# A change to a kernel

A Trainium2 kernel in Tile for eight cores. Each change is traced through the code before it is run; then its result is given, and at the end why.

## The inputs

From the reference program:

~~~python
D_MODEL = 1024
BATCH = 1
SEQ = 512
DEPTH = 1
POOL_WINDOWS = (2, 4, 8, 16)
POOL_GROUPS = 4
POOL_W = D_MODEL // 2
POOL_GC = POOL_W // POOL_GROUPS
HEAD_DIM = 64
B_HEADS = 8
B_W = B_HEADS * HEAD_DIM
IDX_HEADS = 8
IDX_DIM = 32
DSA_TOPK = 256
C_HEADS = 8
C_KV_GROUPS = 2
C_W = C_HEADS * HEAD_DIM
KVW = C_KV_GROUPS * HEAD_DIM
CMP_LEN = 32
CMP_STRIDE = 16
SLC_LEN = 64
SLC_N = 16
WIN = 512
FORCE_BONUS = 1e4
N_BRANCH = 3
QBLK = 128
LN_EPS = 1e-5
NEG = -1e30
ALPHA = (2 * DEPTH) ** 0.25
BETA = (8 * DEPTH) ** -0.25
IN_WIDTHS = (POOL_W, POOL_W,
             B_W, HEAD_DIM, HEAD_DIM, B_W,
             IDX_HEADS * IDX_DIM, IDX_DIM, IDX_HEADS,
             C_W, KVW, KVW, KVW, KVW, KVW, KVW,
             C_HEADS * 3, C_W,
             N_BRANCH * D_MODEL)
N_IN = sum(IN_WIDTHS)
kernel_name = "hybrid_pool_dsa_nsa_deepnorm"
_drawn_inputs = setup_float32
def setup_float32(seed: int = 0) -> dict:
    key = jax.random.key(0)
    ks = jax.random.split(key, 19)
    nrm = lambda k, shape, s: jax.random.normal(k, shape, jnp.float32) * s
    L, D = DEPTH, D_MODEL
    return {
        "x": nrm(ks[0], (BATCH, SEQ, D), 1.0),
        "w_in": nrm(ks[1], (L, D, N_IN), D ** -0.5),
        "b_in": nrm(ks[2], (L, N_IN), 0.02),
        "pool_w": nrm(ks[3], (L, POOL_GROUPS, POOL_GC, POOL_GC), POOL_GC ** -0.5),
        "pool_b": nrm(ks[4], (L, POOL_GROUPS, POOL_GC), 0.02),
        "pool_scale": 1.0 + nrm(ks[5], (L, POOL_W), 0.02),
        "cmp_pos_k": nrm(ks[6], (L, CMP_LEN, HEAD_DIM), 0.1),
        "cmp_pos_v": nrm(ks[7], (L, CMP_LEN, HEAD_DIM), 0.1),
        "cmp_w1_k": nrm(ks[8], (L, CMP_LEN * HEAD_DIM, HEAD_DIM), (CMP_LEN * HEAD_DIM) ** -0.5),
        "cmp_w2_k": nrm(ks[9], (L, HEAD_DIM, HEAD_DIM), HEAD_DIM ** -0.5),
        "cmp_w1_v": nrm(ks[10], (L, CMP_LEN * HEAD_DIM, HEAD_DIM), (CMP_LEN * HEAD_DIM) ** -0.5),
        "cmp_w2_v": nrm(ks[11], (L, HEAD_DIM, HEAD_DIM), HEAD_DIM ** -0.5),
        "w_proj_a": nrm(ks[12], (L, POOL_W, D), POOL_W ** -0.5 * BETA),
        "w_proj_b": nrm(ks[13], (L, B_W, D), B_W ** -0.5 * BETA),
        "w_proj_c": nrm(ks[14], (L, C_W, D), C_W ** -0.5 * BETA),
        "w_o": nrm(ks[15], (L, D, D), D ** -0.5 * BETA),
        "ln_g": 1.0 + nrm(ks[16], (L, D), 0.02),
        "ln_b": nrm(ks[17], (L, D), 0.02),
    }
def setup_float32(seed=0):
    import zlib
    import numpy as np
    out = dict(_drawn_inputs(seed))
    spreads = {}
    factors = {'b_in': 8.0,
     'pool_b': 8.0,
     'pool_scale': 8.0,
     'cmp_pos_k': 8.0,
     'cmp_pos_v': 8.0,
     'cmp_w1_k': 8.0,
     'cmp_w2_k': 8.0,
     'cmp_w1_v': 4.354,
     'cmp_w2_v': 4.023,
     'w_proj_b': 3.043,
     'w_proj_c': 2.923,
     'ln_g': 2.86,
     'ln_b': 2.874}
    for name, (base, spread) in spreads.items():
        noise = np.random.default_rng([zlib.crc32(name.encode()), seed]).standard_normal(out[name].shape)
        drawn = base * np.exp(spread * noise) if base else spread * noise
        out[name] = __import__('jax').numpy.asarray(drawn.astype(out[name].dtype))
    for name, factor in factors.items():
        out[name] = (out[name] * factor).astype(out[name].dtype)
    return out
def setup_inputs():
    return {k: jnp.asarray(v).astype(jnp.bfloat16) for k, v in setup_float32(0).items()}
~~~

## The kernel

This version passes the check below. Parts that the changes do not touch are left out, as marked.

~~~python
import numpy as np
import ml_dtypes
import concourse.bass as bass
from concourse import mybir
F32 = mybir.dt.float32
BF = mybir.dt.bfloat16
A = mybir.AluOpType
AF = mybir.ActivationFunctionType
AX = mybir.AxisListType
GROUPS = [list(range(8))]
TK = 13
NEG = -1e30
ALPHA = 2.0 ** 0.25
RES = 4.75
SC = RES / (4.0 * ALPHA)
CE = {}
CL = {}
def _layout():
    off = 0
    for n, w in (("mb", 256), ("pat", 128), ("hm8", 8), ("hmn", 24), ("hm4", 8), ("bm16", 8)):
        CE[n] = (off, off + w)
        off += w
    CE["_"] = (0, off)
    off = 0
    for n, w in (("cm", 128), ("cmpm", 128), ("valid", 4), ("bm", 4), ("b0", 128), ("b1", 128), ("bs", 16),
                 ("pair", 128)):
        CL[n] = (off, off + w)
        off += w
    CL["_"] = (0, off)
_layout()
def _consts():
    ce = np.zeros((8, 128, CE["_"][1]), np.float32)
    cl = np.zeros((8, 128, CL["_"][1]), np.float32)
    p = np.arange(128)
    for r in range(8):
        e = {k: ce[r][:, s:t] for k, (s, t) in CE.items()}
        l = {k: cl[r][:, s:t] for k, (s, t) in CL.items()}
        pos = np.arange(512)
        tk = 128 * (pos // 128) + 8 * (pos % 16) + (pos % 128) // 16
        tie = -(2.0 ** (-120 + tk // 8)) * (1 + (tk % 8) / 8.0)
        t = 8 * np.arange(64) + r
        mb = np.where(tk[None, :] <= t[:, None], tie[None, :], NEG)
        e["mb"][:64] = mb[:, :256]
        e["mb"][64:] = mb[:, 256:]
        e["pat"][:] = (p[:, None] % 16 == p[None, :] % 16)
        for i in range(4):
            e["bm16"][:, i] = ((p % 64) // 16 == i)
        a = p % 16
        hh = p // 16
        e["hm8"][p, hh] = 1
        for n in range(3):
            e["hmn"][p, 8 * n + (hh + 4 * (n == 2)) % 8] = 1
        e["hm4"][p, p // 32] = 1
        kk = np.arange(128)
        tkd = 8 * (kk % 16) + kk // 16
        tq = 8 * a + r
        l["cm"][:] = np.where(tkd[None, :] <= tq[:, None], 0.0, NEG)
        for i in range(4):
            for n in range(32):
                ok = (n < 31) & (16 * n + 31 <= 128 * i + tq)
                l["cmpm"][:, 32 * i + n] = np.where(ok, 0.0, NEG)
            l["valid"][:, i] = (128 * i + tq >= 31)
            l["bm"][:, i] = (p // 32 == i)
        w = (2, 4, 8, 16)[r // 2]
        s_tok = tkd
        for name, base in (("b0", 0), ("b1", 1000)):
            to = tkd
            d = to[None, :] - s_tok[:, None]
            cnt = np.minimum(base + to + 1, w)
            l[name][:] = ((d >= 0) & (d < w)) / cnt[None, :] - (d == 0)
        sp = np.arange(16)
        to = 128 + 8 * (sp % 2) + sp // 2
        d = to[None, :] - s_tok[:, None]
        l["bs"][:] = ((d >= 0) & (d < w)) / float(w)
        l["pair"][:] = ((p[:, None] % 32) == (p[None, :] % 32)) / 4.0
    return ce.astype(ml_dtypes.bfloat16), cl.astype(ml_dtypes.bfloat16)
PLAN = """
post:P pz0:P kpos:A knat0:A tk0:V pbk:P knat1:A tk1:V pz1:P bks:A tk2:V kdt:G pairf:G tk3:V axi:G qsw3:P tk4:V tz:A prg:P tk5:V nms3:V ph:P
cgs:A zz:A poz:P cgb:G tk6:V exs3:A nmw3:V prh:P tk7:V cgr:A hp:A qsw2:P exw3:A cgm:G tk8:V pax0:P hallt:G nmw2:V gat:G rcs3:V nms2:V pax1:P
tk9:V exs2:A igs0:G igs3:V tk10:V dgs3:A igw3:G tk11:V exw2:A qsw1:P rcs2:V igs2:G ts3:P tk12:V axs:A pg2a:P nms1:V h1:G evs3:A topb:V
rcw3:V mg:V exs1:A ppl:P igs1:V thr0:V dgs2:A igw0:G pg2b:P dgw3:V th:A thr:V pls:A mask:V taz:G hk:V ts2:P gs2:A qd2:P rcw2:V nmw1:V tw3:P
nmd2:V evs2:A qd3:P pkc:P exw1:A igw2:V pya:P szz:V pvs2:P kcm:A exd2:A pvs3:P rcs1:V pg0a:P nmd3:V zbt:G ya:A rcw1:V igw1:G dgs1:V rcd2:V
dgw2:A ts1:P yam:V exd3:A hv:G qsw0:P pg0b:P nms0:V dgw1:A nmw0:V zat:G evs1:V exs0:A evw3:V dgd2:A pcm:P exw0:A qd0:P pvc:P rcd3:V gs0:A
nmd0:V td2:P dgd3:V qd1:P mc:V tw2:P evd2:A rcs0:V pg1a:P dgs0:V vcs:A rcw0:V exd0:A dgw0:V vcz:G evw2:A rcd0:V nmd1:V pe:A td3:P dgd0:V
pg1b:P yz0:G evd3:V exd1:A smr:V ts0:P pcb:V tw1:P gs1:A pvw3:P evw1:V pvw2:P pvd3:P evs0:A rcd1:V pvs1:P gdt:G dgd1:A tw0:P ptc:P pm0:P
ptcs:A evw0:A pvs0:P pvC:P pvd2:P td0:P pvw1:P td1:P evd0:A pvw0:P warm:A pm0x:P yc:V pvd0:P xr1:P evd1:V pm2:P yb1:V m_a:V pvd1:P pm2x:P
yb0:V pmb1:P m_c:V xr0:P mac:V pmb0:P mb1:V mT1:V o10:P mb0:V o11:P mT0:V o00:P bn1:V o01:P ar1:V ag1:V pst1:P bn0:V ~mm cp1:V ~mm ar0:V
sts1:V ~mm ag0:V n1_1:V sd1:A pst0:P rstd1:V cp0:V of1:V sts0:V n1_0:V fin1:G sd0:A rstd0:V of0:V fin0:G
"""
DBGNC=[]
class Order:
    def __init__(self):
        self.ops = {}
    def op(self, name, eng, deps, fn):
        assert name not in self.ops
        self.ops[name] = (eng, deps, fn)
    def run(self, filler):
        done = set()
        for k, item in enumerate(PLAN.split()):
            if item[0] == "~":
                filler(f"filler{k}", item[1:])
                continue
            name, e = item.split(":")
            eng, deps, fn = self.ops[name]
            assert name not in done and e in eng and all(d in done or d not in self.ops for d in deps)
            done.add(name)
            _i0 = DBGNC[0].get_next_instruction_name().split('-')[1]
            if len(eng) > 1:
                fn(e)
            else:
                fn()
            print('OPX', name, e, _i0, DBGNC[0].get_next_instruction_name().split('-')[1], flush=True)
        assert len(done) == len(self.ops)
def input_shard_spec():
    ax = ("core_a", "core_b", "hbm")
    return {
        "pool_b": (None, ("core_a", "core_b"), "hbm"),
        "pool_scale": (None, ax),
        "pool_w": (None, ("core_a", "core_b"), None, "hbm"),
    }
def kernel(tc, ins, outs):
    nc = tc.nc
    ce_np, cl_np = _consts()
    DBGNC.append(nc)
    id_d = nc.inline_tensor(np.eye(128, dtype=np.float32).astype(ml_dtypes.bfloat16), name="const_id")
    ce_d = nc.inline_tensor(ce_np, name="const_early")
    cl_d = nc.inline_tensor(cl_np, name="const_late")
    with tc.tile_pool(name="sb", bufs=1) as sb, \
            tc.tile_pool(name="rot", bufs=4) as rot, \
            tc.tile_pool(name="pmm", bufs=2, space=bass.MemoryType.PSUM) as pmm, \
            tc.tile_pool(name="ps", bufs=3, space=bass.MemoryType.PSUM) as psp, \
            tc.tile_pool(name="pt", bufs=2, space=bass.MemoryType.PSUM) as ptp, \
            tc.tile_pool(name="po", bufs=1, space=bass.MemoryType.PSUM) as pop, \
            tc.manual_schedule():
        _body(tc, ins, outs, id_d, ce_d, cl_d, sb, rot, pmm, psp, ptp, pop)
def _body(tc, ins, outs, id_d, ce_d, cl_d, sb, rot, pmm, psp, ptp, pop):
    nc = tc.nc
    x = ins["x"][0]
    w = ins["w_in"][0]
    b = ins["b_in"]
    wk = w.rearrange("(k p) c -> p k c", p=128)
    V, G, ACT, PE, SP = nc.vector, nc.gpsimd, nc.scalar, nc.tensor, nc.sync
    def mm(name):
        return pmm.tile([128, 512], F32, name=name, tag="mm")
    def T(shape, dt, name):
        return sb.tile(shape, dt, name=name)
    idt = T([128, 128], BF, "idt")
    ball = T([1, 7360], BF, "ball")
    xo_r = T([64, 1024], BF, "xo_r")
    ce = T([128, CE["_"][1]], BF, "ce")
    cl = T([128, CL["_"][1]], BF, "cl")
    wiq = T([128, 8, 256], BF, "wiq")
    wik = T([128, 8, 40], BF, "wik")
    wbk = T([128, 8, 64], BF, "wbk")
    wcg = T([128, 8, 24], BF, "wcg")
    w0 = T([128, 8, 128], BF, "w0")
    wv = T([128, 8, 40], BF, "wv")
    wq = T([128, 8, 128], BF, "wq")
    wz = T([128, 8, 128], BF, "wz")
    wax = T([128, 8, 128], BF, "wax")
    wg = T([128, 8, 384], BF, "wg")
    brow = T([1, 1024], BF, "brow")
    ident = idt[:]
    def E(n):
        return ce[:, CE[n][0]:CE[n][1]]
    def L(n):
        return cl[:, CL[n][0]:CL[n][1]]
    def cols(lo, n, per):
        return wk[:, :, lo:lo + 8 * per][:, :, bass.ds(pid * per, n)]
# ... lines 170 to 184 left out
    zeros = T([128, 64], BF, "zeros")
# ... lines 186 to 198 left out
    ACT.activation(tab[:], ones[:, 0:1], AF.Exp)
    wm = mm("wm")
    for _ in range(7):
        PE.matmul(wm[:], wsrc[:, 0:128], wsrc[:], start=True, stop=True)
# ... lines 203 to 218 left out
    with tc.collective(replica_groups=GROUPS, shared_outs=so, sems=14) as cc:
        S = cc.sems
        bcast = cc.remote_dma_broadcast_einops
        def b4(out, lo, t, xx, off, n):
            G.tensor_copy(out.rearrange("p (t c) -> p t c", t=t),
                          ball[:, lo:lo + t * xx].rearrange("p (t x) -> p t x", t=t)[:, :, bass.ds(off, n)])
# ... lines 225 to 233 left out
        xtp = ptp.tile([128, 8, 64], BF, name="xtp", tag="pt")
# ... lines 235 to 239 left out
        xj = T([128, 4, 8, 16], BF, "xj")
        ACT.activation(xj[:], xtp[:].rearrange("p k (j a) -> p j k a", j=4), AF.Copy)
        xjk = xj[:].rearrange("p j k a -> p (j k) a")
        xak = xall[:].rearrange("p j k r a -> p (j k) r a")
        def xgather(j):
            lo, hi = (0, 6, 19, 32)[j:j + 2]
            inc = bcast(xak[:, lo:hi], xjk[:, lo:hi], remote_sem=S[8 + j], repeat="R p q a -> S p q R a")
            cc.wait_inc(S[8 + j], inc, acquire=[xak[:, lo:hi]])
        xgather(0)
        pk = mm("pk")
        for k in range(8):
            for q in range(4):
# ... lines 252 to 279 left out
        for i in range(2):
            for par in range(2):
                r0 = 64 * par + 32 * i
                SP.dma_start(out=w1[r0:r0 + 16, :, 64 * i:64 * i + 64], in_=ins[names[i][0]][0].rearrange("(m t d) e -> t d m e", t=2, d=64)[par][bass.ds(dch, 16)])
        piq = mm("piq")
        for hf in range(2):
            o = piq[:, 64 * hf:64 * hf + 64]
            for k in range(8):
                PE.matmul(o, wiq[:, k, 128 * hf:128 * hf + 128], xo[:, k, :], start=(k == 0), stop=False)
            PE.matmul(o, ball[:, 2176 + 128 * hf:2304 + 128 * hf], ones[:, 0:64], start=False, stop=True)
        prs = mm("prs")
        for k in range(8):
            PE.matmul(prs[0:64, 0:8], xo[:, k, :], wik[:, k, 32:40], start=(k == 0), stop=False)
# ... lines 293 to 298 left out
        V.tensor_tensor(iwb[:], prs[0:64, None, 0:8].to_broadcast([64, 4, 8]), E("bm16")[0:64, 0:4][:, :, None].to_broadcast([64, 4, 8]), A.mult)
        prx = mm("prx")
        PE.matmul(prx[:, 0:32], E("pat")[0:64], iwb[:].rearrange("p i c -> p (i c)"), start=True, stop=True)
        iw8 = T([128, 4, 8], F32, "iw8")
# ... lines 303 to 309 left out
        def dm(ap):
            return ap.rearrange("p (r j a) -> p j r a", j=4, r=8)
        def bo(ap):
            return ap.rearrange("p (j r a) -> p j r a", j=4, r=8)
        def projk(p, wt, lo, ks):
            for k in ks:
                PE.matmul(p[:], wt[:, k, lo:lo + 128], xall[:, :, k].rearrange("p j r a -> p j (r a)"), start=(k == 0), stop=(k == 7))
        ikf = ikd[:].rearrange("p j r a -> p (j r a)")
        rel = []
        for i in range(3, -1, -1):
            n = 128 * (i + 1)
            pr = psp.tile([128, 512], F32, name=f"pr{i}", tag="s") if i % 2 else ptp.tile([128, 512], F32, name=f"pr{i}", tag="pt")
# ... lines 322 to 324 left out
            if i in (0, 3):
                ACT.activation(rl[:], pr[:, 0:n], AF.Relu)
            else:
                V.tensor_scalar(rl[:], pr[:, 0:n], 0.0, None, A.max)
            rel.insert(0, rl)
        psc = mm("psc")
        for hf in (1, 0):
            PE.matmul(psc[64 * hf:64 * hf + 64, 0:256], ident[:, 64 * hf:64 * hf + 64], E("mb"), start=True, stop=False, skip_group_check=True)
        for i in (3, 2, 0, 1):
            for hf in (1, 0):
                lo = 256 * hf
                hi = min(128 * (i + 1), lo + 256)
                if hi > lo:
                    PE.matmul(psc[64 * hf:64 * hf + 64, 0:hi - lo], selw[:, 64 * i:64 * i + 64], rel[i][:, lo:hi], start=False,
                              stop=(i == (2 if hf else 1)), skip_group_check=True)
        sc = T([128, 256], F32, "sc")
        top = T([128, 128], F32, "top")
        wa = [T([128, 256], F32, f"wa{i}") for i in range(2)]
        def topk_steps():
            cur = psc[:, 0:256]
            for j in range(16):
                V.max(top[:, 8 * j:8 * j + 8], cur)
                yield
                if j < 15:
                    V.match_replace(wa[j % 2][:], top[:, 8 * j:8 * j + 8], cur, -3e38)
                    cur = wa[j % 2][:]
                    yield
        tk = topk_steps()
        def topk(n):
            for _ in range(n):
                next(tk, None)
        topk(2)
        ACT.activation(sc[:], psc[:, 0:256], AF.Copy)
        pb = psp.tile([128, 512], F32, name="pb", tag="s")
        for t in range(6):
# ... lines 360 to 362 left out
        wm2 = psp.tile([128, 512], F32, name="wm2", tag="s")
# ... lines 364 to 366 left out
        bh = T([128, 6], F32, "bh")
        ACT.activation(bc[:, 0:6], pb[:, 0:6], AF.Copy)
        ACT.activation(bc[64:128, 6:8], pb[64:128, 6:8], AF.Copy)
        G.tensor_scalar(bh[:], bc[:, 0:6], 0.5, None, A.mult)
        bq8 = T([128, 2], F32, "bq8")
        G.tensor_scalar(bq8[:], bc[:, 0:2], 0.125, None, A.mult)
        bcs = T([128, 2], F32, "bcs")
        G.tensor_scalar(bcs[:], bc[:, 1:3], SC, None, A.mult)
        pbs = T([128, 1], F32, "pbs")
        G.tensor_tensor(pbs[64:128], bc[64:128, 6:7], bc[64:128, 7:8], A.mult)
        pq = mm("pq")
        projk(pq, wq, 0, range(8))
        qs = T([128, 512], BF, "qs")
        qsv = qs[:].rearrange("p (s i a) -> p s i a", s=8, i=4)
        ACT.activation(dm(qs[0:64]), bo(pq[0:64]), AF.Identity, bias=bq8[0:64, 1:2], scale=0.125)
        tot2 = bcast(qd[0:64], qsv[0:64], remote_sem=S[4], rearrange="R d S i a -> S d i R a")
        cc.wait_inc(S[4], tot2, acquire=[qd[0:64]])
        zaz = T([128, 512], BF, "zaz")
        taz = T([128, 512], BF, "taz")
        ACT.activation(dm(zaz[64:128]), bo(pq[64:128]), AF.Identity, bias=bcs[64:128, 0:1], scale=SC)
        ACT.activation(dm(taz[64:128]), bo(pq[64:128]), AF.Tanh, bias=bh[64:128, 1:2], scale=0.5)
        p0 = mm("p0")
        projk(p0, w0, 0, range(8))
        kblk = T([64, 512], BF, "kblk")
        ACT.activation(kblk[:], p0[0:64], AF.Identity, bias=bc[0:64, 0:1])
        ACT.activation(dm(qs[64:128]), bo(p0[64:128]), AF.Identity, bias=bq8[64:128, 0:1], scale=0.125)
        tot = 0
        for i in range(2):
# ... lines 395 to 403 left out
        pv = psp.tile([128, 512], F32, name="pv", tag="s")
# ... lines 405 to 417 left out
        def f_knat(sh):
            ACT.activation(knat[64 * sh:64 * sh + 64, 1 - sh:513 - sh].rearrange("p (j a r) -> p j a r", r=8, j=4),
                           p0[0:64].rearrange("p (j r a) -> p j a r", r=8, j=4), AF.Identity, bias=bc[0:64, 0:1])
        bks = T([64, 64], BF, "bks")
        cgs = T([64, 24], F32, "cgs")
# ... lines 423 to 426 left out
        po2 = pop.tile([128, 2, 4, 64], F32, name="po2", tag="o")
        oc = po2[:, 0]
        ob = po2[:, 1]
        Q = Order()
        op = Q.op
        t_ = {}
# ... lines 433 to 450 left out
        def f_pbk():
            pbk = t_["pbk"] = ptp.tile([128, 512], F32, name="pbk", tag="pt")
            for k in range(8):
                PE.matmul(pbk[0:64, 0:64], wbk[:, k, :], xo[:, k, :], start=(k == 0), stop=False)
            PE.matmul(pbk[0:64, 0:64], ball[:, 1536:1600], ones[:, 0:64], start=False, stop=True)
        op("pbk", "P", ["wbk"], f_pbk)
        op("bks", "A", ["pbk"], lambda: ACT.activation(bks[:], t_["pbk"][0:64, 0:64], AF.Copy))
        def f_kdt():
            inc = bcast(kd[0:64].rearrange("p (j r a) -> p j r a", j=4, r=8), bks[:].rearrange("p (j a) -> p j a", j=4), remote_sem=S[2], repeat="R p j a -> S p j R a")
            cc.wait_inc(S[2], inc, acquire=[kd[0:64]])
            G.tensor_copy(wg[0:1, 0, 0:1], bks[0:1, 0:1])
            for k in range(4):
                SP.dma_start(out=wg[:, 2 * k:2 * k + 2], in_=cols(4288, 384, 384)[:, 2 * k:2 * k + 2])
            late_loads()
        op("kdt", "G", ["bks"], f_kdt)
        def f_prg():
            prg = t_["prg"] = ptp.tile([128, 512], F32, name="prg", tag="pt")
            for k in range(8):
                PE.matmul(prg[0:64, 0:24], xo[:, k, :], wcg[:, k, :], start=(k == 0), stop=False)
            PE.matmul(prg[0:64, 0:24], ones[:, 0:64], ball[:, 3752:3776], start=False, stop=True)
# ... lines 471 to 473 left out
        cgb = T([64, 4, 24], BF, "cgb")
        def f_cgb(e):
            X = G if e == "G" else V
            X.tensor_scalar(cgs[:], cgs[:], 1.0, 0.5, A.add, A.mult)
            X.tensor_tensor(cgb[:], cgs[:, None, :].to_broadcast([64, 4, 24]), E("bm16")[0:64, 0:4][:, :, None].to_broadcast([64, 4, 24]), A.mult)
        op("cgb", "GV", ["cgs"], f_cgb)
        def f_prh():
            t_["prh"] = mm("prh")
            PE.matmul(t_["prh"][:, 0:96], E("pat")[0:64], cgb[:].rearrange("p i c -> p (i c)"), start=True, stop=True)
        op("prh", "P", ["cgb"], f_prh)
        cgr = T([128, 4, 8, 3], F32, "cgr")
        op("cgr", "A", ["prh"], lambda: ACT.activation(cgr[:].rearrange("p i h n -> p (i h n)"), t_["prh"][:, 0:96], AF.Copy))
        gat = T([128, 4, 3], F32, "gat")
        cgm = T([128, 4, 3, 8], F32, "cgm")
        op("cgm", "GV", ["cgr"], lambda e: (G if e == "G" else V).tensor_tensor(cgm[:], cgr[:].rearrange("p i h n -> p i n h"), E("hmn").rearrange("p (n h) -> p n h", n=3)[:, None, :, :].to_broadcast([128, 4, 3, 8]), A.mult))
        def f_gat(e):
            X = G if e == "G" else V
            for lv in (4, 2, 1):
                X.tensor_tensor(gat[:] if lv == 1 else cgm[:, :, :, 0:lv], cgm[:, :, :, 0:lv] if lv > 1 else cgm[:, :, :, 0], cgm[:, :, :, lv:2 * lv] if lv > 1 else cgm[:, :, :, 1], A.add)
            X.tensor_tensor(gat[:, :, 0:1], gat[:, :, 0:1], L("valid")[:, :, None], A.mult)
        op("gat", "GV", ["cgm"], f_gat)
        zz = T([128, 512], BF, "zz")
        tz = T([128, 512], BF, "tz")
        szz = T([128, 8, 64], BF, "szz")
        def f_proj(key, wt, lo, part):
            def f():
                if part == 0:
                    t_[key] = mm(key)
                projk(t_[key], wt, lo, range(4 * part, 4 * part + 4))
            return f
# ... lines 504 to 507 left out
        op("szz", "V", ["zz"], lambda: V.scalar_tensor_tensor(szz[:].rearrange("p r t -> p (r t)"), tz[:], 1.0, zz[:], A.add, A.mult))
        axs = T([128, 4, 128], BF, "axs")
        pls = T([128, 512], BF, "pls")
        ya = T([128, 8, 64], BF, "ya")
        yaf = ya[64:128].rearrange("p r t -> p (r t)")
        def f_pax(part):
            def f():
                if part == 0:
                    t_["pax"] = mm("pax")
                for j in (2 * part, 2 * part + 1):
                    for k in range(8):
                        PE.matmul(t_["pax"][:, 128 * j:128 * j + 128], xall[:, j, k].rearrange("p r a -> p (r a)"), wax[:, k, :], start=(k == 0), stop=(k == 7))
            return f
# ... lines 521 to 523 left out
        def f_ppl():
            ppl = t_["ppl"] = mm("ppl")
            for j in range(4):
                PE.matmul(ppl[:, 128 * j:128 * j + 128], axs[:, j, :], L("b0") if j == 0 else L("b1"), start=True, stop=(j == 0))
                if j:
                    PE.matmul(ppl[:, 128 * j:128 * j + 128].rearrange("p (r a) -> p r a", r=8)[:, :, 0:2], axs[:, j - 1, :], L("bs"), start=False, stop=True)
        op("ppl", "P", ["axs"], f_ppl)
        op("pls", "A", ["ppl"], lambda: ACT.activation(pls[:], t_["ppl"][:], AF.Copy))
        def f_pya():
            t_["pya"] = mm("pya")
            PE.matmul(t_["pya"][64:128, :], pw[:], pls[:], start=True, stop=True)
        op("pya", "P", ["pls", "pw"], f_pya)
        op("ya", "A", ["pya"], lambda: ACT.activation(dm(yaf), bo(t_["pya"][64:128, :]), AF.Identity, bias=pbs[64:128], scale=bc[64:128, 7:8]))
        def f_taz(e):
            if e == "V":
                V.scalar_tensor_tensor(taz[64:128], taz[64:128], 1.0, zaz[64:128], A.add, A.mult)
            else:
                G.tensor_scalar(taz[64:128], taz[64:128], 1.0, None, A.add)
                G.tensor_tensor(taz[64:128], taz[64:128], zaz[64:128], A.mult)
        op("taz", "GV", [], f_taz)
        op("yam", "GV", ["ya", "taz"], lambda e: (G if e == "G" else V).tensor_tensor(yaf, yaf, taz[64:128], A.mult))
        def f_zb(idx, sem):
            def f():
                tot3 = 0
                for i in idx:
                    src = (ya[64:128], szz[0:64], szz[64:128])[i]
                    for e in range(2):
                        tot3 += bcast(zb[i][64 * e:64 * e + 64], src, remote_sem=S[sem], rearrange="R d S t -> S d R t")
                cc.wait_inc(S[sem], tot3, acquire=[zb[i][sl] for i in idx for sl in (slice(0, 64), slice(64, 128))])
            return f
        op("zat", "G", ["yam"], f_zb((0,), 13))
        op("zbt", "G", ["szz"], f_zb((1, 2), 5))
        gs = T([128, 3, 8, 64], BF, "gs")
        for n in range(3):
            op(f"pg{n}a", "P", ["wg"], f_proj(f"pg{n}a", wg, 128 * n, 0))
            op(f"pg{n}b", "P", [f"pg{n}a"], f_proj(f"pg{n}a", wg, 128 * n, 1))
            op(f"gs{n}", "A", [f"pg{n}b"], lambda n=n: ACT.activation(dm(gs[:, n].rearrange("p r t -> p (r t)")), bo(t_[f"pg{n}a"][:]), AF.Tanh, bias=bh[:, 3 + n:4 + n], scale=0.5))
        def f_gd():
            inc = bcast(gd[:], gs[:], remote_sem=S[6], rearrange="R p n S t -> S p R n t")
            cc.wait_inc(S[6], inc, acquire=[gd[:]])
        op("gdt", "G", ["gs0", "gs1", "gs2"], f_gd)
        def f_post():
            t_["post"] = ptp.tile([48, 32], BF, name="post", tag="pt")
            PE.transpose(t_["post"][:], posr[:], ident[0:32, 0:32])
        op("post", "P", [], f_post)
        def f_kpos():
            for sh in range(2):
                ACT.activation(knat[64 * sh:64 * sh + 48, 513 - sh:545 - sh], t_["post"][:], AF.Copy)
        op("kpos", "A", ["post"], f_kpos)
        hp = T([128, 33], F32, "hp")
        def f_ph():
            ph = t_["ph"] = mm("ph")
            for m in range(16):
                PE.matmul(ph[:, 0:33], w1[:, m, :], knat[:, 2 * m + 1:2 * m + 514:16], start=(m == 0), stop=(m == 15))
        op("ph", "P", ["kpos", "knat0", "knat1", "w1"], f_ph)
        op("hp", "A", ["ph"], lambda: ACT.activation(hp[:], t_["ph"][:, 0:33], AF.Copy))
        def f_hall():
            inc = bcast(hall[:], hp[:], remote_sem=S[7], repeat="R p c -> S p R c")
            cc.wait_inc(S[7], inc, acquire=[hall[:]])
        op("hallt", "G", ["hp"], f_hall)
        h1 = T([128, 2, 2, 33], F32, "h1")
        hg = T([128, 2, 33], F32, "hg")
        xh = T([128, 2, 32], F32, "xh")
        th = T([128, 2, 32], F32, "th")
        hf_ = T([128, 2, 32], F32, "hf")
        hk = T([64, 2, 32], BF, "hk")
        hv4 = T([128, 2, 4, 32], BF, "hv4")
        kcm = T([128, 32], BF, "kcm")
        vcs = T([128, 128], F32, "vcs")
        vcz = T([128, 4, 128], BF, "vcz")
        def f_h1(e):
            X = G if e == "G" else V
            hv = hall[:].rearrange("p (g r) c -> p g r c", g=2)
            X.tensor_tensor(h1[:], hv[:, :, 0:2], hv[:, :, 2:4], A.add)
            X.tensor_tensor(hg[:], h1[:, :, 0], h1[:, :, 1], A.add)
            X.tensor_tensor(xh[:], hg[:, :, 0:32], hg[:, :, 32:33].to_broadcast([128, 2, 32]), A.add)
        op("h1", "GV", ["hall"], f_h1)
        op("th", "A", ["h1"], lambda: ACT.activation(th[:], xh[:], AF.Tanh, scale=0.5))
        def f_hk(e):
            X = G if e == "G" else V
            X.tensor_tensor(hf_[:], th[:], xh[:], A.mult)
            X.tensor_tensor(hk[:], hf_[0:64], xh[0:64], A.add)
        op("hk", "GV", ["th"], f_hk)
        op("hv", "G", ["hk"], lambda: G.tensor_tensor(hv4[64:128], hf_[64:128, :, None, :].to_broadcast([64, 2, 4, 32]), xh[64:128, :, None, :].to_broadcast([64, 2, 4, 32]), A.add))
        def f_pkc():
            t_["pkc"] = mm("pkc")
            for gg in range(2):
                PE.matmul(t_["pkc"][64 * gg:64 * gg + 64, 0:32], w2[0:64], hk[:, gg], start=True, stop=True)
        op("pkc", "P", ["hk"], f_pkc)
        op("kcm", "A", ["pkc"], lambda: ACT.activation(kcm[:], t_["pkc"][:, 0:32], AF.Copy, scale=0.5))
        def f_pvc():
            t_["pvc"] = mm("pvc")
            for gg in range(2):
                PE.matmul(t_["pvc"][:, 64 * gg:64 * gg + 64], hv4[64:128, gg].rearrange("p q n -> p (q n)"), w2[64:128], start=True, stop=True)
        op("pvc", "P", ["hv"], f_pvc)
        op("vcs", "A", ["pvc"], lambda: ACT.activation(vcs[:], t_["pvc"][:, 0:128], AF.Copy, scale=0.5))
        op("vcz", "GV", ["vcs"], lambda e: (G if e == "G" else V).tensor_tensor(vcz[:], vcs[:, None, :].to_broadcast([128, 4, 128]), L("bm")[:, :, None].to_broadcast([128, 4, 128]), A.mult))
        mc = T([128, 4], F32, "mc")
        pe = T([128, 4, 32], F32, "pe")
        sm = T([128, 4], F32, "sm")
        scl = T([128, 4], F32, "scl")
        pcb = T([128, 4, 32], BF, "pcb")
        ptcs = T([128, 128], BF, "ptcs")
        def f_pcm():
            pcm = t_["pcm"] = psp.tile([128, 4, 32], F32, name="pcm", tag="s")
            PE.matmul(pcm[:].rearrange("p i n -> p (i n)"), ident, L("cmpm"), start=True, stop=False, skip_group_check=True)
            for i in range(4):
                for gg in range(2):
                    sl = slice(64 * gg, 64 * gg + 64)
                    PE.matmul(pcm[sl, i, :], qc[sl, i, 4 * gg:4 * gg + 4].rearrange("p h a -> p (h a)"), kcm[sl], start=False, stop=(i == 3), skip_group_check=True)
        op("pcm", "P", ["kcm", "qc"], f_pcm)
        op("mc", "V", ["pcm"], lambda: V.reduce_max(mc[:], t_["pcm"][:], axis=AX.X, negate=True))
        def f_pe():
            for i in range(4):
                ACT.activation(pe[:, i], t_["pcm"][:, i], AF.Exp, bias=mc[:, i:i + 1], accum_out=sm[:, i:i + 1])
        op("pe", "A", ["mc"], f_pe)
        op("smr", "V", ["pe"], lambda: V.reciprocal(sm[:], sm[:]))
        def f_pcb(e):
            X = G if e == "G" else V
            X.tensor_tensor(scl[:], gat[:, :, 0], sm[:], A.mult)
            X.tensor_tensor(pcb[:], pe[:], scl[:, :, None].to_broadcast([128, 4, 32]), A.mult)
        op("pcb", "GV", ["smr", "gat"], f_pcb)
        def f_ptc():
            t_["ptc"] = ptp.tile([128, 128], BF, name="ptc", tag="pt")
            PE.transpose(t_["ptc"][:], pcb[:].rearrange("p i n -> p (i n)"), ident)
        op("ptc", "P", ["pcb"], f_ptc)
        op("ptcs", "A", ["ptc"], lambda: ACT.activation(ptcs[:], t_["ptc"][:], AF.Copy))
        def f_pvC():
            for i in range(4):
                for gg in range(2):
                    PE.matmul(oc[64 * gg:64 * gg + 64, i, :], vcz[:, i, 64 * gg:64 * gg + 64], ptcs[:, 64 * gg:64 * gg + 64],
                              start=False, stop=False, skip_group_check=True)
        op("pvC", "P", ["ptcs", "vcz", "poz"], f_pvC)
        prev = []
        for k in range(TK):
            op(f"tk{k}", "V", prev, lambda: topk(1))
            prev = [f"tk{k}"]
        topb = T([64, 128], F32, "topb")
        mg = T([64, 129], F32, "mg")
        thr0 = T([64, 1], F32, "thr0")
        thr = T([128, 1], F32, "thr")
        op("topb", "V", prev, lambda: V.tensor_copy(topb[:], top[64:128, :]))
        def f_mg():
            V.tensor_tensor(mg[:, 0:127], top[0:64, 0:127], topb[:, 0:127][:, ::-1], A.min)
            V.tensor_copy(mg[:, 127:128], top[0:64, 127:128])
            V.tensor_copy(mg[:, 128:129], topb[:, 127:128])
        op("mg", "V", ["topb"], f_mg)
        op("thr0", "V", ["mg"], lambda: V.reduce_max(thr0[:], mg[:], axis=AX.X))
        def f_thr():
            for hf in range(2):
                V.tensor_scalar(thr[64 * hf:64 * hf + 64], thr0[:], -1e29, None, A.max)
        op("thr", "V", ["thr0"], f_thr)
        def f_mask():
            for hf in range(2):
                sl = slice(64 * hf, 64 * hf + 64)
                V.tensor_scalar(kd[64:128, 256 * hf:256 * hf + 256], sc[sl, :], thr[sl, :], NEG, A.is_lt, A.mult)
        op("mask", "V", ["thr"], f_mask)
        def attend(nm, i, qsel, kk, diag, gate, o, vsel, rowsel, deps, vdeps):
            n = 128 * (i + 1)
# ... lines 683 to 690 left out
            if not diag:
                def f_q():
                    sx = t_["s" + x_] = psp.tile([128, 512], F32, name=f"s{x_}", tag="s")
                    PE.matmul(sx[:, 0:n], qsel(i), kk[:, 0:n], start=True, stop=True)
                op(qn, "P", deps, f_q)
            elif nm == "s":
                def f_qq():
                    for bi in range(2):
                        t_["s" + "sw"[bi] + str(i)] = psp.tile([128, 512], F32, name="s" + "sw"[bi] + str(i), tag="s")
                    for last in range(2):
                        for bi in range(2):
                            for gg in range(2):
                                sl = slice(64 * gg, 64 * gg + 64)
                                c = 64 * (gg ^ bi)
                                o_ = t_["s" + "sw"[bi] + str(i)][c:c + 64, n - 128 if last else 0:n]
                                if last:
                                    PE.matmul(o_, ident[sl, sl], L("cm")[sl], start=False, stop=True, skip_group_check=True)
                                else:
                                    PE.matmul(o_, qc[sl, i, 4 * gg:4 * gg + 4].rearrange("p h a -> p (h a)"), kx[bi][sl, 0:n], start=True, stop=False, skip_group_check=True)
                op(f"qsw{i}", "P", deps, f_qq)
            if diag:
                qn = f"qsw{i}"
            op("nm" + x_, "V", [qn], lambda: V.reduce_max(nmx[:], t_["s" + x_][:, 0:n], axis=AX.X, negate=True))
            op("ex" + x_, "A", ["nm" + x_], lambda: ACT.activation(p[:, 0:n], t_["s" + x_][:, 0:n], AF.Exp, bias=nmx[:], accum_out=su[:]))
            op("rc" + x_, "V", ["ex" + x_], lambda: V.reciprocal(rc[:], su[:]))
            src = ident
            if gate is not None:
                ig = T([128, 128], BF, f"ig{x_}")
                src = ig[:]
                op("ig" + x_, "GV", ["gat"], lambda e: (G if e == "G" else V).tensor_scalar(ig[:], ident, gate, None, A.mult))
            def f_dg(e):
                if e == "V":
                    V.tensor_scalar(dg[:], src, rc[:], None, A.mult)
                else:
                    ACT.activation(dg[:], src, AF.Copy, scale=rc[:])
            op("dg" + x_, "AV", ["rc" + x_] + (["ig" + x_] if gate is not None else []), f_dg)
            def f_t():
                pt = t_["t" + x_] = ptp.tile([128, 512], F32, name=f"pt{x_}", tag="pt")
                for j in range(i + 1):
                    PE.matmul(pt[:, 128 * j:128 * j + 128], p[:, 128 * j:128 * j + 128], dg[:], start=True, stop=True)
            op("t" + x_, "P", ["dg" + x_], f_t)
            def f_ev(e):
                d = pts[:, 0:i + 1].rearrange("p j c -> p (j c)")
                if e == "A":
                    ACT.activation(d, t_["t" + x_][:, 0:n], AF.Copy)
                else:
                    V.tensor_copy(d, t_["t" + x_][:, 0:n])
            op("ev" + x_, "AV", ["t" + x_], f_ev)
            def f_pv():
                for j in range(i + 1):
                    for gg in range(2):
                        PE.matmul(o[64 * gg:64 * gg + 64, i, :], vsel(j, gg), rowsel(pts, j, gg), start=False, stop=False, skip_group_check=True)
            op("pv" + x_, "P", ["ev" + x_, "poz"] + vdeps, f_pv)
        for i in range(3, -1, -1):
            for bi in range(2):
                attend("sw"[bi], i, None, None, True, gat[:, i, 1 + bi:2 + bi], oc,
                       lambda j, gg, bi=bi: vt[:, j, bi].rearrange("p r c -> p (r c)")[:, 64 * gg:64 * gg + 64],
                       lambda pts, j, gg, bi=bi: pts[:, j, 64 * (gg ^ bi):64 * (gg ^ bi) + 64], ["kx", "qc"], ["vt"])
        for i in range(3, -1, -1):
            attend("d", i, lambda i: qd[:, i].rearrange("p h a -> p (h a)"), kd[:], False, None, ob,
                   lambda j, gg: vb[:, j].rearrange("p r c -> p (r c)"),
                   lambda pts, j, gg: pts[:, j, :].rearrange("p (h e a) -> p e h a", e=2, a=16)[:, gg], ["mask", "kd"], ["vb"])
        tiles = [f"{nm}{i}" for nm in "swd" for i in range(4)]
        axi = T([128, 128], BF, "axi")
        pairf = T([128, 128], F32, "pairf")
        yz0 = T([128, 4, 64], BF, "yz0")
        ybh = [T([128, 4, 32], BF, f"yb{h}") for h in range(2)]
        yc = T([128, 4, 64], BF, "yc")
        m_a = T([128, 512], BF, "m_a")
        m_b = [T([128, 8, 32], BF, f"m_b{h}") for h in range(2)]
        m_c = T([128, 512], BF, "m_c")
        mac = T([128, 512], BF, "mac")
        mT = [T([128, 8, 32], BF, f"mT{h}") for h in range(2)]
        op("axi", "G", [], lambda: G.tensor_scalar(axi[:], ident, RES, None, A.mult))
        op("pairf", "G", [], lambda: G.tensor_copy(pairf[:], L("pair")))
        def f_yz0():
            for e in range(2):
                G.tensor_copy(yz0[64 * e:64 * e + 64], zb[0][64 * e:64 * e + 64, e::2, :])
        op("yz0", "G", ["za"], f_yz0)
        def f_yc():
            for gg in range(2):
                sl = slice(64 * gg, 64 * gg + 64)
                V.tensor_tensor(yc[sl].rearrange("p q (i a) -> p i q a", i=4), oc[sl].rearrange("p i (q a) -> p i q a", q=4),
                                zb[2][sl, 4 * gg:4 * gg + 4].rearrange("p q (i a) -> p i q a", i=4), A.mult)
        op("yc", "V", ["zb", "pvC"] + ["pv" + x_ for x_ in tiles if x_[0] != "d"], f_yc)
        def f_yb(h):
            def f():
                for e in range(2):
                    sl = slice(64 * e, 64 * e + 64)
                    V.tensor_tensor(ybh[h][sl].rearrange("p q (i a) -> p i q a", i=2), ob[sl, 2 * h:2 * h + 2].rearrange("p i (q a) -> p i q a", q=4),
                                    zb[1][sl, e::2, :].rearrange("p q (i a) -> p i q a", i=4)[:, 2 * h:2 * h + 2], A.mult)
            return f
        def f_pm(n, y, part):
            def f():
                if part == 0:
                    t_[f"pm{n}"] = mm(f"pm{n}")
                for dt in range(4 * part, 4 * part + 4):
                    for q in range(4):
                        PE.matmul(t_[f"pm{n}"][:, 64 * dt:64 * dt + 64], wp[n][:, q, 128 * dt:128 * dt + 128], y[:, q, :], start=(q == 0), stop=(q == 3))
            return f
        def f_pm1(h):
            def f():
                t_[f"pmb{h}"] = pm = mm(f"pmb{h}")
                for dt in range(8):
                    for q in range(4):
                        PE.matmul(pm[:, 32 * dt:32 * dt + 32], wp[1][:, q, 128 * dt:128 * dt + 128], ybh[h][:, q, :], start=(q == 0), stop=(q == 3))
            return f
        for n, nm, y, yn, m in ((0, "a", yz0, "yz0", m_a), (2, "c", yc, "yc", m_c)):
            op(f"pm{n}", "P", [yn, f"wp{n}"], f_pm(n, y, 0))
            op(f"pm{n}x", "P", [f"pm{n}"], f_pm(n, y, 1))
            op("m_" + nm, "V", [f"pm{n}x", "gd"], lambda n=n, m=m: V.scalar_tensor_tensor(m[:], gdv[:, n], 1.0, t_[f"pm{n}"][:], A.add, A.mult))
        op("mac", "GV", ["m_a", "m_c"], lambda e: (G if e == "G" else V).tensor_tensor(mac[:], m_a[:], m_c[:], A.add))
        def f_xr(h):
            def f():
                po = t_[f"po{h}"] = psp.tile([128, 256], F32, name=f"pout{h}", tag="s")
                PE.matmul(po[:], wsrc[:, 0:128], wsrc[:, 0:256], start=True, stop=False, skip_group_check=True)
                for c in range(2):
                    for eq in range(4):
                        PE.matmul(po[32 * eq:32 * eq + 32, 128 * c:128 * c + 128], xo[:, 2 * eq + c, 32 * h:32 * h + 32], axi[:],
                                  start=False, stop=False, skip_group_check=True)
            return f
        for h in range(2):
            op(f"xr{h}", "P", ["axi", "pe"] + ["ex" + x_ for x_ in tiles], f_xr(h))
        def tok(ap, h):
            return ap.rearrange("p (d t) -> p d t", t=64)[:, :, 32 * h:32 * h + 32]
        def f_o(h, part):
            def f():
                for k in range(4 * part, 4 * part + 4):
                    for eq in range(4):
                        PE.matmul(t_[f"po{h}"][32 * eq:32 * eq + 32, :], mT[h][:, k, :], wo[:, k, 256 * eq:256 * eq + 256],
                                  start=False, stop=(k == 7), skip_group_check=True)
            return f
        eps = T([128, 1], F32, "eps")
        G.memset(eps[:], 16e-5 * SC * SC)
        ofin = [T([128, 256], BF, f"ofin{h}") for h in range(2)]
        fin_order = []
        def layernorm(h):
            st = T([128, 6], F32, f"st{h}")
            ag = T([128, 2], F32, f"ag{h}")
            sts = T([128, 2], F32, f"sts{h}")
            nv = T([128, 1], F32, f"nv{h}")
            sd = T([128, 1], F32, f"sd{h}")
            rstd = T([128, 1], F32, f"rstd{h}")
            n1 = T([128, 256], F32, f"n1_{h}")
            def pov():
                return t_[f"po{h}"][:]
            op(f"bn{h}", "V", [f"o{h}1"], lambda: V.bn_stats(st[:], pov()))
            op(f"ar{h}", "V", [f"bn{h}"], lambda: V.bn_aggr(ag[:], st[:]))
            op(f"ag{h}", "V", [f"ar{h}"], lambda: V.scalar_tensor_tensor(ag[:, 1:2], ag[:, 0:1], ag[:, 0:1], ag[:, 1:2], A.mult, A.add))
            def f_pst():
                t_[f"pst{h}"] = ptp.tile([128, 2], F32, name=f"pst{h}", tag="pt")
                PE.matmul(t_[f"pst{h}"][:], pairf[:], ag[:], start=True, stop=True)
            op(f"pst{h}", "P", [f"ag{h}", "pairf"], f_pst)
            op(f"cp{h}", "V", [f"pst{h}"], lambda: V.tensor_copy(sts[:], t_[f"pst{h}"][:]))
            op(f"sts{h}", "V", [f"cp{h}"], lambda: V.scalar_tensor_tensor(nv[:], sts[:, 0:1], sts[:, 0:1], sts[:, 1:2], A.mult, A.subtract))
            op(f"sd{h}", "A", [f"sts{h}", "warm"], lambda: ACT.activation(sd[:], nv[:], AF.Sqrt, bias=eps[:], scale=-1.0))
            op(f"n1_{h}", "V", [f"cp{h}", "ln"], lambda: V.scalar_tensor_tensor(n1[:], pov(), sts[:, 0:1], lng[:], A.subtract, A.mult))
            op(f"rstd{h}", "V", [f"sd{h}"], lambda: V.reciprocal(rstd[:], sd[:]))
            op(f"of{h}", "V", [f"n1_{h}", f"rstd{h}"], lambda: V.scalar_tensor_tensor(ofin[h][:], n1[:], rstd[:], lnb[:], A.mult, A.add))
            def f_fin():
                fin_order.append(h)
                inc = 0
                for eq in range(4):
                    inc += bcast(fin[32 * h:32 * h + 32, :, eq, :], ofin[h][32 * eq:32 * eq + 32], remote_sem=S[h], repeat="R p e -> S p R e")
                cc.wait_inc(S[h], inc, acquire=[fin[32 * h:32 * h + 32]])
            op(f"fin{h}", "G", [f"of{h}"], f_fin)
        for h in (1, 0):
            op(f"yb{h}", "V", ["zb"] + [f"pvd{i}" for i in (2 * h, 2 * h + 1)], f_yb(h))
            op(f"pmb{h}", "P", [f"yb{h}", "wp1"], f_pm1(h))
            op(f"mb{h}", "V", [f"pmb{h}", "gd"], lambda h=h: V.scalar_tensor_tensor(m_b[h][:], tok(gdv[:, 1], h), 1.0, t_[f"pmb{h}"][:, 0:256].rearrange("p (d t) -> p d t", t=32), A.add, A.mult))
            op(f"mT{h}", "V", [f"mb{h}", "mac"], lambda h=h: V.tensor_tensor(mT[h][:], m_b[h][:], tok(mac[:], h), A.add))
            op(f"o{h}0", "P", [f"mT{h}", f"xr{h}", "woa"], f_o(h, 0))
            op(f"o{h}1", "P", [f"o{h}0", "wob"], f_o(h, 1))
            layernorm(h)
        warm = T([1, 1], F32, "warm")
        op("warm", "A", ["ex" + x_ for x_ in tiles] + ["pe", "gs0", "gs1", "gs2", "tz", "th"], lambda: ACT.activation(warm[:], ones[:, 0:1], AF.Sqrt))
        def f_filler(name, ring):
            wmx = mm(name)
            PE.matmul(wmx[:], wsrc[:, 0:128], wsrc[:], start=True, stop=True)
        topk(31 - 2 - TK)
        Q.run(f_filler)
        ov = outs[0][0].rearrange("(i r) d -> i r d", r=8)
        for h in fin_order:
            SP.dma_start(out=ov[32 * h:32 * h + 32], in_=fin[32 * h:32 * h + 32].rearrange("i r q e -> i r (q e)"))
~~~

## The check

Each version is built for the chip and then run in the instruction-level simulator with its race detector on. The run must end, and the outputs must be finite and agree with the reference within bounds. A version can fail by a data race, a semaphore race, a deadlock, NaN or inf, wrong values, a read of memory that it has not written, or a refusal by the build. The simulator fills memory that was never written with NaN and refuses most reads of bytes that still belong to an earlier tile. Tile gives a tile its slot at its first write; tiles of one tag take their slots in the order in which the code first writes them, while other ready work may be reordered; a deadlock over slots is found when the kernel is built.

## Change 1, to the kernel above

~~~diff
--- before.py
+++ after.py
@@ -75,19 +75,18 @@
         l["pair"][:] = ((p[:, None] % 32) == (p[None, :] % 32)) / 4.0
     return ce.astype(ml_dtypes.bfloat16), cl.astype(ml_dtypes.bfloat16)
 PLAN = """
-post:P pz0:P kpos:A knat0:A tk0:V pbk:P knat1:A tk1:V pz1:P bks:A tk2:V kdt:G pairf:G tk3:V axi:G qsw3:P tk4:V tz:A prg:P tk5:V nms3:V ph:P
-cgs:A zz:A poz:P cgb:G tk6:V exs3:A nmw3:V prh:P tk7:V cgr:A hp:A qsw2:P exw3:A cgm:G tk8:V pax0:P hallt:G nmw2:V gat:G rcs3:V nms2:V pax1:P
-tk9:V exs2:A igs0:G igs3:V tk10:V dgs3:A igw3:G tk11:V exw2:A qsw1:P rcs2:V igs2:G ts3:P tk12:V axs:A pg2a:P nms1:V h1:G evs3:A topb:V
-rcw3:V mg:V exs1:A ppl:P igs1:V thr0:V dgs2:A igw0:G pg2b:P dgw3:V th:A thr:V pls:A mask:V taz:G hk:V ts2:P gs2:A qd2:P rcw2:V nmw1:V tw3:P
-nmd2:V evs2:A qd3:P pkc:P exw1:A igw2:V pya:P szz:V pvs2:P kcm:A exd2:A pvs3:P rcs1:V pg0a:P nmd3:V zbt:G ya:A rcw1:V igw1:G dgs1:V rcd2:V
-dgw2:A ts1:P yam:V exd3:A hv:G qsw0:P pg0b:P nms0:V dgw1:A nmw0:V zat:G evs1:V exs0:A evw3:V dgd2:A pcm:P exw0:A qd0:P pvc:P rcd3:V gs0:A
-nmd0:V td2:P dgd3:V qd1:P mc:V tw2:P evd2:A rcs0:V pg1a:P dgs0:V vcs:A rcw0:V exd0:A dgw0:V vcz:G evw2:A rcd0:V nmd1:V pe:A td3:P dgd0:V
-pg1b:P yz0:G evd3:V exd1:A smr:V ts0:P pcb:V tw1:P gs1:A pvw3:P evw1:V pvw2:P pvd3:P evs0:A rcd1:V pvs1:P gdt:G dgd1:A tw0:P ptc:P pm0:P
-ptcs:A evw0:A pvs0:P pvC:P pvd2:P td0:P pvw1:P td1:P evd0:A pvw0:P warm:A pm0x:P yc:V pvd0:P xr1:P evd1:V pm2:P yb1:V m_a:V pvd1:P pm2x:P
-yb0:V pmb1:P m_c:V xr0:P mac:V pmb0:P mb1:V mT1:V o10:P mb0:V o11:P mT0:V o00:P bn1:V o01:P ar1:V ag1:V pst1:P bn0:V ~mm cp1:V ~mm ar0:V
-sts1:V ~mm ag0:V n1_1:V sd1:A pst0:P rstd1:V cp0:V of1:V sts0:V n1_0:V fin1:G sd0:A rstd0:V of0:V fin0:G
+post:P pz0:P kpos:A knat0:A tk0:V pbk:P knat1:A tk1:V pz1:P bks:A tk2:V pairf:G kdt:G tk3:V axi:G qsw3:P tk4:V tz:A prg:P tk5:V nms3:V poz:P
+cgs:A zz:A ph:P cgb:G tk6:V exs3:A nmw3:V prh:P tk7:V hp:A cgr:A qsw2:P exw3:A rcs3:V hallt:G tk8:V cgm:G pax0:P nms2:V gat:G rcw3:V tk9:V
+exs2:A pax1:P tk10:V igs0:G rcs2:V igw3:V tk11:V dgw3:A igw0:G nmw2:V qsw1:P axs:A tw3:P tk12:V igs2:G pg2a:P exw2:A nms1:V igw2:G topb:V
+evw3:A igs3:V mg:V h1:G dgs3:A ppl:P rcw2:V nmw1:V exs1:A pvw3:P thr0:V pg2b:P igs1:V pls:A thr:V rcs1:V igw1:G dgw2:V th:A mask:V exw1:A
+hk:G ts3:P dgs1:V gs2:A qd1:P rcw1:V dgs2:V qd3:P taz:G dgw1:V nmd1:V evs3:A ts2:P pkc:P nmd3:V qd2:P kcm:A pya:P exd1:A evs2:V pg0a:P
+exd3:A rcd1:V nmd2:V ya:A szz:V pcm:P ts1:P exd2:A tw1:P rcd3:V mc:V pg0b:P zbt:G yam:V pe:A dgd3:V rcd2:V zat:G dgd1:V dgd2:V hv:G evw1:V
+qsw0:P pg1a:P gs0:A nmw0:V smr:V nms0:V evs1:V pcb:G exw0:A exs0:A pvc:P rcw0:V qd0:P dgw0:V td2:P vcs:A rcs0:V td3:P nmd0:V evd2:A dgs0:V
+pg1b:P vcz:V evd3:A yz0:G exd0:A ts0:P tw0:P pvs1:P rcd0:V gs1:A evs0:V pvw1:P pvd2:P evw0:V ptc:P dgd0:V pvs0:P tw2:P ptcs:A gdt:G pvd3:P
+evw2:A td0:P pvw0:P pvs2:P yb1:V evd0:A pvs3:P warm:A pvC:P pvd0:P pvw2:P pm0:P yc:V td1:P pm0x:P evd1:A pm2:P m_a:V pvd1:P pm2x:P yb0:V
+pmb1:P m_c:V xr1:P mac:V pmb0:P mb1:V mT1:V o10:P mb0:V xr0:P mT0:V o11:P o00:P bn1:V o01:P ar1:V ag1:V pst1:P bn0:V ~mm cp1:A sts1:V ~mm
+ar0:V n1_1:V ~mm sd1:A ~mm rstd1:V ag0:V of1:V pst0:P cp0:A sts0:V fin1:G n1_0:V sd0:A rstd0:V of0:V fin0:G
 """
-DBGNC=[]
 class Order:
     def __init__(self):
         self.ops = {}
@@ -104,12 +103,10 @@
             eng, deps, fn = self.ops[name]
             assert name not in done and e in eng and all(d in done or d not in self.ops for d in deps)
             done.add(name)
-            _i0 = DBGNC[0].get_next_instruction_name().split('-')[1]
             if len(eng) > 1:
                 fn(e)
             else:
                 fn()
-            print('OPX', name, e, _i0, DBGNC[0].get_next_instruction_name().split('-')[1], flush=True)
         assert len(done) == len(self.ops)
 def input_shard_spec():
     ax = ("core_a", "core_b", "hbm")
@@ -121,7 +118,6 @@
 def kernel(tc, ins, outs):
     nc = tc.nc
     ce_np, cl_np = _consts()
-    DBGNC.append(nc)
     id_d = nc.inline_tensor(np.eye(128, dtype=np.float32).astype(ml_dtypes.bfloat16), name="const_id")
     ce_d = nc.inline_tensor(ce_np, name="const_early")
     cl_d = nc.inline_tensor(cl_np, name="const_late")
@@ -841,8 +837,8 @@
                 t_[f"pst{h}"] = ptp.tile([128, 2], F32, name=f"pst{h}", tag="pt")
                 PE.matmul(t_[f"pst{h}"][:], pairf[:], ag[:], start=True, stop=True)
             op(f"pst{h}", "P", [f"ag{h}", "pairf"], f_pst)
-            op(f"cp{h}", "V", [f"pst{h}"], lambda: V.tensor_copy(sts[:], t_[f"pst{h}"][:]))
-            op(f"sts{h}", "V", [f"cp{h}"], lambda: V.scalar_tensor_tensor(nv[:], sts[:, 0:1], sts[:, 0:1], sts[:, 1:2], A.mult, A.subtract))
+            op(f"cp{h}", "AV", [f"pst{h}"], lambda e: V.tensor_copy(sts[:], t_[f"pst{h}"][:]) if e == "V" else ACT.activation(sts[:], t_[f"pst{h}"][:], AF.Copy))
+            op(f"sts{h}", "V", [f"pst{h}"], lambda: V.scalar_tensor_tensor(nv[:], t_[f"pst{h}"][:, 0:1], t_[f"pst{h}"][:, 0:1], t_[f"pst{h}"][:, 1:2], A.mult, A.subtract))
             op(f"sd{h}", "A", [f"sts{h}", "warm"], lambda: ACT.activation(sd[:], nv[:], AF.Sqrt, bias=eps[:], scale=-1.0))
             op(f"n1_{h}", "V", [f"cp{h}", "ln"], lambda: V.scalar_tensor_tensor(n1[:], pov(), sts[:, 0:1], lng[:], A.subtract, A.mult))
             op(f"rstd{h}", "V", [f"sd{h}"], lambda: V.reciprocal(rstd[:], sd[:]))
~~~

### Trace

1. The hunks, in order.
 - PLAN is replaced: same op names, new order and some new engine letters. It touches PSUM tags "mm" (2 slots), "s" (3), "pt" (2) and the queues of the four engines that PLAN names (P, A, V, G).
 - DBGNC and the print go. They touch no memory.
 - `cp{h}` may run on "AV". It reads pst{h} (PSUM, [128,2] F32) and writes sts (SBUF).
 - `sts{h}` depends on `pst{h}` rather than `cp{h}`. All three of its operands now come from `t_[f"pst{h}"]`.

2. Debug removal. The prints and `get_next_instruction_name` emit no instruction in the printed lines, and nothing else uses DBGNC. Closed.

3. Does the new PLAN satisfy the assertion `all(d in done or d not in self.ops ...)`?
 - Chain s3: qsw3, nms3, exs3, rcs3, igs3, dgs3, ts3, evs3, pvs3, in that order.
 - Chain w3: exw3, rcw3, igw3, dgw3, tw3, evw3, pvw3, with gat before igw3 and poz before pvw3.
 - Middle chain d1: mask, qd1, nmd1, exd1, rcd1, dgd1, td1, evd1, pvd1.
 - Last chain: o01, bn0, ar0, ag0, pst0, cp0, sts0, n1_0, sd0, rstd0, of0, fin0.
 - yc needs pvC and eight pv ops. pvs2, pvs3, pvC and pvw2 all precede it. yb1 follows pvd2 and pvd3.
 - Engine letters: vcz:V, evs2:V, pcb:G and cp1:A are all in their allowed sets.
 The assertion holds.

4. Can the "mm" ring (2 slots) deadlock? Allocation order is pz, ph, prh, pax, pg2, ppl, pkc, pya, pg0, pg1, pvc, pm0, pm2, pmb1, pmb0, fillers.
 - First: ph takes p0's slot, whose readers knat0 and knat1 are issued earlier. prh takes pz's slot, and tz and zz are earlier.
 - Middle: pkc takes ppl's slot, with pls earlier. pg1a takes pya's, with ya earlier. pvc takes pg0's, with gs0 between pg1a and pvc.
 - Last: pmb1 takes pm0's slot after m_a, and pmb0 takes pm2's after m_c. Fillers follow mb1 and mb0.
 Every release precedes its taker in the order, so no cycle forms.

5. The "s" ring (3 slots): s3, w3, s2, w2, s1, w1, d1, d3, d2, pcm, s0, w0, d0, po1, po0.
 - w2 needs s3 freed: exs3 precedes qsw2. s1 and w1 need exw3 and exs2, which precede qsw1.
 - pcm needs exd1, which is earlier. qsw0 needs exd3 and exd2, both earlier. qd0 needs mc and pe, both earlier.
 - xr1 needs exw0 and xr0 needs exs0; both are earlier.
 Closed by the order of the PLAN text.

6. The "pt" ring (2 slots): post, pbk, prg, tw3, ts3, ts2, ts1, tw1, td2, td3, ts0, tw0, ptc, tw2, td0, td1, pst1, pst0.
 - ts3 needs prg's reader cgs, which is earlier. ts2 needs evw3, earlier. tw1 needs evs2, earlier.
 - ptc needs evs0, tw2 needs evw0, td0 needs ptcs; all are earlier.
 - pst1 needs evd0 and pst0 needs evd1, both issued. No cycle.

7. A moved read: `pairf:G kdt:G` was `kdt:G pairf:G`. pairf runs `G.tensor_copy(pairf[:], L("pair"))`, which reads cl. f_kdt calls `late_loads()`, which is partly left out. Could cl be loaded there? The line that loads cl is not printed. pairf is declared with an empty dependency list, which fits cl being loaded earlier, but proves nothing. It stays open and carries little weight.

8. cp on ScalarE. `ACT.activation(sts[:], pst, AF.Copy)` reads PSUM and writes F32 SBUF, which the Trainium skill's PSUM page allows. n1_{h} still depends on `cp{h}` and reads `sts[:, 0:1]`; Tile places the wait between ScalarE and VectorE. cp1 on ScalarE and sts1 on VectorE both read pst1's bank. Reads against reads collide on the chip, but Tile serialises any same-bank pair of two engines within a tensor. No race.

9. Are the new operands of sts legal? The line is `V.scalar_tensor_tensor(nv[:], t_[f"pst{h}"][:, 0:1], t_[f"pst{h}"][:, 0:1], t_[f"pst{h}"][:, 1:2], A.mult, A.subtract)`.
 - in0 is pst[:, 0:1], a tensor input from PSUM.
 - The scalar is pst[:, 0:1], a [P,1] pointer. Pointer scalars do not count.
 - in1 is pst[:, 1:2], a second tensor input from PSUM.
 The tile comes from `ptp`, declared with `space=bass.MemoryType.PSUM`, so both are in PSUM for certain. The Trainium skill's PSUM page states that a VectorE instruction may take at most one tensor input from PSUM, and that trn2 given two reads the second as zeros without an error. Neither scalar_tensor_tensor nor these operands fall under its named exceptions.

10. Does any removed copy matter here? Formerly `cp{h}` moved pst into sts in SBUF, and sts{h} read sts[:, 0:1] and sts[:, 1:2], with no PSUM input at all. The other VectorE ops printed keep to one: `n1_` has pov() and lng, `m_` has gdv and pm, yb has ob and zb. So sts1 and sts0 are the only places with two.

11. What follows if it does run with zeros? nv becomes mean² instead of mean² − E[x²]. sd takes `scale=-1.0, bias=eps`, with eps 16e-5·SC². Then sqrt(eps − mean²) is a root of a negative number wherever mean² exceeds eps, and elsewhere a far too small deviation. That gives NaN or large errors in ofin. If a simulator reads both operands plainly, the values are the same as before.

12. Weighing. The rings, the order, the semaphores and cp on ScalarE close. The one certain fault on every schedule is the second PSUM tensor input of sts1 and sts0, an operand form the hardware does not allow. It is met at the build if the builder checks operands, before any run. Whether the builder holds to this rule is not printed, so a pass remains quite possible, and NaN after zeros is a further alternative. The forecast is a refusal by the build at sts1.

Verdict before the run: the build refuses it (chance of passing: 39 in 100).

### Result

The version was refused by the build.

~~~text
ValueError: I-1378: both tensor inputs of this Vector instruction are in PSUM, and the engine takes the second as zeros. Copy one of them to SBUF first
I-1378 was traced at kernel.py:972
~~~

## Trying a fix

Step 9 found it: I-1378, traced at kernel.py:972, names the two PSUM tensor inputs of `sts{h}`, `pst[:, 0:1]` and `pst[:, 1:2]`. Passing the second as a pointer scalar of `tensor_scalar` leaves one tensor input and still needs no `cp{h}`. Other printed VectorE lines have no such pair.

~~~diff
--- before.py
+++ after.py
@@ -839,5 +839,5 @@
             op(f"pst{h}", "P", [f"ag{h}", "pairf"], f_pst)
             op(f"cp{h}", "AV", [f"pst{h}"], lambda e: V.tensor_copy(sts[:], t_[f"pst{h}"][:]) if e == "V" else ACT.activation(sts[:], t_[f"pst{h}"][:], AF.Copy))
-            op(f"sts{h}", "V", [f"pst{h}"], lambda: V.scalar_tensor_tensor(nv[:], t_[f"pst{h}"][:, 0:1], t_[f"pst{h}"][:, 0:1], t_[f"pst{h}"][:, 1:2], A.mult, A.subtract))
+            op(f"sts{h}", "V", [f"pst{h}"], lambda: V.tensor_scalar(nv[:], t_[f"pst{h}"][:, 0:1], t_[f"pst{h}"][:, 0:1], t_[f"pst{h}"][:, 1:2], A.mult, A.subtract))
             op(f"sd{h}", "A", [f"sts{h}", "warm"], lambda: ACT.activation(sd[:], nv[:], AF.Sqrt, bias=eps[:], scale=-1.0))
             op(f"n1_{h}", "V", [f"cp{h}", "ln"], lambda: V.scalar_tensor_tensor(n1[:], pov(), sts[:, 0:1], lng[:], A.subtract, A.mult))
~~~

One tensor input from PSUM remains, and both pointer scalars are F32 columns of the same tile, so the dtype rule holds. The value is still mean² minus the averaged square, and the dependency on `pst{h}` stays. New risk: the builder may refuse two pointer scalars in PSUM. The refusal may also have hidden a fault of the new PLAN, chiefly `pairf` reading `cl` before `late_loads()`. Both seem less likely than a pass. Chance of passing: 78 in 100.

The patched version passed the check.

The run confirms that the build accepts `tensor_scalar` with one PSUM tensor input and two PSUM pointer scalars, and that the outputs agree with the reference; the patched version was not run on a chip. The patch cures the fault, adds no order and keeps the whole change: `sts{h}` still depends on `pst{h}` alone. The forecast's worries about the pointer scalars and about `pairf` reading `cl` did not come true.

## Why change 1 failed

The rule that decides the case is the limit of one PSUM tensor input per Vector instruction, with pointer scalars left out of the count. The build's message and the Trainium skill's PSUM page both give the limit; that pointer scalars do not count is from the page, and the accepted patch agrees with it. Before the change, `V.tensor_copy(sts[:], t_[f"pst{h}"][:])` put both columns in SBUF and `sts{h}` read `sts` only; that copy protected it.

On a chip. The build refuses this version, so no program exists and nothing reaches a chip.

The trace in hindsight. The forecast was right. Step 9 decided it, and step 10 rightly found that `sts{h}` no longer reads the copy, though `cp{h}` itself stays and `n1_{h}` still reads it. The passing run of the patched version, which keeps the new PLAN and `cp{h}` on ScalarE, bears out the conclusions of steps 3 to 6 and 8. Step 7 rested on a left-out line, the loading of `cl`; the same run met no read of unwritten memory at `pairf`, so its worry is settled for this PLAN. Step 12's doubt whether the builder holds to the rule is settled: it does. Step 11's NaN was never run, as the build refused the version first.

To carry over. When a change bypasses a PSUM-to-SBUF copy and lets a Vector instruction read the PSUM tile directly, count its tensor inputs in PSUM, leaving out pointer scalars: more than one is refused. The PSUM page excepts only the inputs of its two `MATCH_VALUE_LOAD` pairs.
